# A change to a kernel

A Trainium2 kernel in raw Bass. Each change is traced through the code before it is run; then its result is given, and at the end why.

## The inputs

From the reference program:

~~~python
D_MODEL = 1024
BATCH = 1
SEQ = 1024
DEPTH = 1
DEC_BATCH = 8
DEC_SEQ = 8
PAST_LEN = 1024
PAGE_SIZE = 128
DIL_GROUPS = ((128, 1), (512, 4), (2048, 16))
N_GROUPS = 3
N_SLOTS = 8
HEAD_DIM = 64
ATT_W = N_GROUPS * N_SLOTS * HEAD_DIM
ATT_OUT = N_SLOTS * HEAD_DIM
ROPE_THETA = 10000.0
BAND_BLOCK = 128
D_CONV = D_MODEL
CONV_WIDTH = 3
PEER_HEADS = 8
PEER_N_KEYS = 128
PEER_N_EXPERTS = PEER_N_KEYS * PEER_N_KEYS
PEER_D_KEY = 256
PEER_TOPK = 16
PEER_CHUNK = 128
LN_EPS = 1e-5
DEEPNORM_ALPHA = (2.0 * DEPTH) ** 0.25
DEEPNORM_BETA = (8.0 * DEPTH) ** -0.25
N_IN = 3 * ATT_W + 3 * D_CONV + 2 * D_MODEL
NEG_INF = -1e30
kernel_name = "dilated_conv_peer_hybrid_step"
~~~

The reference program's inputs, by name, type and shape:

~~~text
x_prompt: float32 [1, 1024, 1024]
x_sample: float32 [8, 8, 1024]
cache_kv_w128: float32 [1, 8, 128, 2, 8, 64]
cache_kv_w512: float32 [1, 8, 512, 2, 8, 64]
cache_kv_w2048: float32 [1, 8, 1024, 2, 8, 64]
state_conv: float32 [1, 8, 2, 1024]
w_in: float32 [1, 1024, 9728]
conv_w: float32 [1, 3, 1024]
w_branch_attn: float32 [1, 512, 1024]
w_branch_conv: float32 [1, 1024, 1024]
w_out: float32 [1, 1024, 1024]
ln1_g: float32 [1, 1024]
ln1_b: float32 [1, 1024]
peer_w_q: float32 [1, 1024, 2048]
peer_keys_1: float32 [1, 128, 128]
peer_keys_2: float32 [1, 128, 128]
peer_u: float32 [1, 16384, 1024]
peer_v: float32 [1, 16384, 1024]
ln2_g: float32 [1, 1024]
ln2_b: float32 [1, 1024]
~~~

## The kernel

This version passes the check below. Parts that the changes do not touch are left out, as marked.

~~~python
import math
from contextlib import ExitStack
import numpy as np
import concourse.bass as bass
from concourse import mybir
from concourse.alu_op_type import AluOpType as ALU
ACT = mybir.ActivationFunctionType
F32 = mybir.dt.float32
F32R = mybir.dt.float32r
BF16 = mybir.dt.bfloat16
U32 = mybir.dt.uint32
AX = mybir.AxisListType
P = 128
D = 1024
KD = D // P
SEQ = 1024
DB, DS = 8, 8
NS = DB * DS
T = SEQ + NS
NT = (T + P - 1) // P
PT = SEQ // P
SLOTS, HD, NG = 8, 64, 3
AW = SLOTS * HD
ATT_W = NG * AW
SP = SLOTS // 2
GROUPS = ((128, 1), (512, 4), (2048, 16))
PREV = (128, 512, 1024)
CHUNKS = ((0, 384), (384, 384), (768, 320))
ALPHA = 2.0 ** 0.25
EPS = 1e-5
SCALE = HD ** -0.5
HEADS, KEYS, TOPK = 8, 128, 16
# ... lines 33 to 38 stand in the diff
    pe.matmul(out, lh, rh, start=first, stop=False)
    pe.matmul(out, lh, rl, start=False, stop=False)
    return pe.matmul(out, ll, rh, start=False, stop=last)
# ... lines 42 to 44 left out
        ps = c.enter_context(nc.psum_tensor("x_ps", [P, 2, D], F32))
# ... lines 46 to 87 left out
def prompt_attn(nc, io, k):
# ... lines 89 to 104 left out
    with ExitStack() as c:
        def sb(n, s, d=F32):
            return c.enter_context(nc.sbuf_tensor(n, s, d))
        def sem(n):
            return nc.alloc_semaphore(n)
# ... lines 110 to 114 left out
        tmp = sb("rope_tmp", [P, 2, W3])
# ... lines 116 to 120 left out
        with nc.sbuf_tensor("w_parts_k", [P, 2, KD, W3], F32R) as w2:
# ... lines 122 to 124 left out
        ps = c.enter_context(nc.psum_tensor("a_ps", [P, 8, 512], F32))
# ... lines 126 to 140 left out
        o_ready = sem("o_ready")
# ... lines 142 to 327 left out
                def turn(r, t):
                    src = qR[:, t % 2] if r == 0 else kR[:, t]
                    pe.wait_ge(rot_done, s * (2 * NT) + (r * NT + t + 1))
                    pe.wait_ge(turn_free, s * (2 * PT) + (r * PT + t + 1))
                    for g in range(NG):
                        m = pe.transpose(ps[:, 4 + t % 2, g * P:(g + 1) * P], src[:, g * P:(g + 1) * P], k["ident"][:])
                    m.then_inc(turned, 1)
# ... lines 335 to 399 left out
def sample_attn(nc, io, k):
    CT = 9
    NEW = NG * DS
# ... lines 403 to 406 left out
        def sb(n, s, d=F32):
            return c.enter_context(nc.sbuf_tensor(n, s, d))
        def sem(n):
            return nc.alloc_semaphore(n)
        C = sb("cache", [P, 2, CT, 2 * AW])
        new = sb("new", [NEW, 2, 3, AW])
# ... lines 413 to 422 left out
        ps = c.enter_context(nc.psum_tensor("b_ps", [P, 8, 512], F32))
# ... lines 424 to 438 left out
        rows = [x[0].rearrange("b r w s e -> b r (w s e)") for x in caches]
# ... lines 440 to 601 left out
            def step(b, x, more):
                scores(b, x)
                if more:
                    turn(b + 1, 1 - x)
                weigh_values(b, x, more)
# ... lines 607 to 609 left out
def conv_gates(nc, io, k):
    UNITS = (0, 2, 1, 3, 4)
    NU, NC = len(UNITS), len(CHUNKS)
    NST = 2 * DB
    CS = NST + 3
    AJ, DJ = 3 * NC, 2 * NC
    with ExitStack() as c:
        def sb(n, s, d=F32):
            return c.enter_context(nc.sbuf_tensor(n, s, d))
        def sem(n):
            return nc.alloc_semaphore(n)
        raw = sb("c_raw", [P, 2, KD, P])
        wh, wl = sb("c_wh", [P, 2, KD, P], F32R), sb("c_wl", [P, 2, KD, P], F32R)
        rows, cs, csj = sb("cs_rows", [CS, D]), sb("cs", [P, KD, CS]), sb("csj", [P, CS])
        ci, z = sb("ci", [P, T]), sb("z", [P, T])
        up, us = sb("u_prompt", [P, 2 + SEQ]), sb("u_sample", [P, DB, 2 + DS])
        gate = sb("gate", [P, 2, T])
        ulast, urows = sb("ulast", [P, KD, 2 + NST]), sb("urows", [2 + NST, D])
        ps = c.enter_context(nc.psum_tensor("c_ps", [P, 8, 512], F32))
# ... lines 629 to 769 left out
def branches(nc, io, k):
    KW = SP + KD
    NC = len(CHUNKS)
    with ExitStack() as c:
        def sb(n, s, d=F32):
            return c.enter_context(nc.sbuf_tensor(n, s, d))
        def sem(n):
            return nc.alloc_semaphore(n)
        raw = sb("r_raw", [P, KW, P])
        wh, wl = sb("r_wh", [P, 2, KW, P], F32R), sb("r_wl", [P, 2, KW, P], F32R)
        gate = sb("r_gate", [P, 2, 2, T])
# ... lines 781 to 783 left out
        ps = c.enter_context(nc.psum_tensor("r_ps", [P, 8, 512], F32))
# ... lines 785 to 788 left out
        gate_in = [sem(f"r_gate_in{x}") for x in range(2)]
# ... lines 790 to 862 left out
        def _(pe):
            pe.sem_inc(br_ready, 2 * NC)
            pe.wait_ge(att_lo, SP)
            with pe.Fori(0, KD // 2) as q:
                for x in range(2):
                    j = q * 2 + x
                    pe.wait_ge(w_lo, j + 2)
                    for y, (a, w) in enumerate(CHUNKS):
                        pe.wait_ge(br_done, j * NC + (y + 1 + NC))
                        for kk in range(SP):
                            split3(pe, ps[:, y, :w], wh[:, x, kk], wl[:, x, kk], atth[:, kk, a:a + w],
                                   attl[:, kk, a:a + w], kk == 0, kk == SP - 1)
                        for kk in range(KD):
                            o = split3(pe, ps[:, NC + y, :w], wh[:, x, SP + kk], wl[:, x, SP + kk],
# ... lines 877 to 888 stand in the diff
            return c.enter_context(nc.sbuf_tensor(f"{name}_{n}", s, F32))
        def sem(n):
            return nc.alloc_semaphore(f"{name}_{n}")
        self.gain_src, self.bias_src = gain, bias
        self.res, self.y = sb("res", [P, 2, D]), sb("y", [P, 2, D])
# ... lines 894 to 900 left out
    def load(self, sp):
        sp.dma_start(self.gain[:], self.gain_src.to_broadcast([P, D])).then_inc(self.consts, 16)
# ... lines 903 to 906 left out
    def stats(self, dve, x, n, update):
        y = self.y[:n, x]
        dve.scalar_tensor_tensor(out=y, in0=self.res[:n, x], scalar=ALPHA, in1=update, op0=ALU.mult,
                                 op1=ALU.add).then_inc(self.summed, 1)
        dve.drain()
        for a in range(2):
            dve.bn_stats(self.st[:n, x, 6 * a:6 * a + 6], y[:, 512 * a:512 * (a + 1)])
        dve.drain()
        dve.bn_aggr(self.mv[:n, x], self.st[:n, x]).then_inc(self.var_ready, 1)
# ... lines 916 to 929 left out
def mix_ln1(nc, io, k):
    WB = 4
    with ExitStack() as c:
        def sb(n, s, d=F32):
            return c.enter_context(nc.sbuf_tensor(n, s, d))
        def sem(n):
            return nc.alloc_semaphore(n)
        N = Norm(nc, c, "n1", io["ln1_g"], io["ln1_b"])
        wraw = sb("o_raw", [P, WB, D])
        wh, wl = sb("o_wh", [P, KD, D], F32R), sb("o_wl", [P, KD, D], F32R)
        raw = sb("m_raw", [P, 2, KD, P])
        mh, ml = sb("m_h", [P, 2, KD, P], F32R), sb("m_l", [P, 2, KD, P], F32R)
        ps = c.enter_context(nc.psum_tensor("m_ps", [P, 2, 2, D], F32))
# ... lines 943 to 947 left out
        h_turned, ht_hi, ht_lo = sem("h_turned"), sem("ht_hi"), sem("ht_lo")
# ... lines 949 to 960 left out
        def _(sp):
            def step(t, x, n):
# ... lines 963 to 966 left out
                if isinstance(t, int) and t == 0:
                    for kk in range(KD):
                        if kk >= WB:
                            sp.wait_ge(w_lo, kk - WB + 1)
                        sp.dma_start(wraw[:, kk % WB], io["w_out"][0, kk * P:(kk + 1) * P]).then_inc(wraw_in[kk % WB], 16)
# ... lines 972 to 974 left out
        def _(act):
            def split(t, x, n):
                act.wait_ge(tile_in[x], (t - x) * 16 + 32)
                act.wait_ge(y_ready, t + 1)
                act.activation(mh[:, x, :, :n], raw[:, x, :, :n], ACT.Copy).then_inc(m_hi, 1)
            split(0, 0, P)
            for kk in range(KD):
                act.wait_ge(wraw_in[kk % WB], 16 * (kk // WB + 1))
                act.activation(wh[:, kk], wraw[:, kk % WB], ACT.Copy).then_inc(w_hi, 1)
# ... lines 984 to 990 stand in the diff
                if not isinstance(t, int) or t:
                    turned(t - 1, 1 - x, P)
                N.root(act, t, x, n)
# ... lines 994 to 996 left out
        def _(dve):
            N.start(dve)
            dve.sem_inc(m_lo, 2)
            dve.sem_inc(ht_lo, 2)
            def split(t, x, n):
                dve.wait_ge(m_hi, t + 1)
                dve.tensor_tensor(ml[:, x, :, :n], raw[:, x, :, :n], mh[:, x, :, :n].bitcast(F32),
                                  ALU.subtract).then_inc(m_lo, 1)
            split(0, 0, P)
            for kk in range(KD):
                dve.wait_ge(w_hi, kk + 1)
# ... lines 1008 to 1016 stand in the diff
                    turned(t - 1, 1 - x, P)
                dve.wait_ge(h_stored, t + 1)
                dve.wait_ge(y_ready, t + 3)
                N.stats(dve, x, n, ps[:n, 0, x])
                N.scale(dve, t, x, n)
# ... lines 1022 to 1024 left out
        def _(pool):
            pool.sem_inc(h_stored, 2)
            pool.wait_ge(N.consts, 32)
            def step(t, x, n):
                N.affine(pool, t, x, n)
                pool.wait_ge(N.ready, t + 1)
                pool.dma_start(io["s_h"][bass.ds(t * P, n)], N.y[:n, x]).then_inc(h_out[x], 16)
                pool.wait_ge(h_out[x], (t - x) * 8 + 16)
                pool.sem_inc(h_stored, 1)
            over_tiles(pool, step)
        @block.tensor
        def _(pe):
            pe.sem_inc(y_ready, 2)
            def turn(t, x, n):
                pe.wait_ge(N.ready, t + 1)
                pe.wait_ge(ht_lo, t + 1)
                for j in range(KD):
                    m = pe.transpose(ps[:, 1, x, j * P:j * P + n], N.y[:n, x, j * P:(j + 1) * P], k["ident"][:n, :n])
                m.then_inc(h_turned, 1)
            def step(t, x, n):
                pe.wait_ge(m_lo, t + 3)
                pe.wait_ge(N.summed, t + 1)
                for a in range(2):
                    for kk in range(KD):
                        if isinstance(t, int) and t == a == 0:
                            pe.wait_ge(w_lo, kk + 1)
# ... lines 1051 to 1054 left out
                if not isinstance(t, int) or t:
                    turn(t - 1, 1 - x, P)
            over_tiles(pe, step)
# ... lines 1058 to 1064 stand in the diff
            return c.enter_context(nc.sbuf_tensor(n, s, d))
        def sem(n):
            return nc.alloc_semaphore(n)
        raw = sb("q_raw", [P, 2, KD, P])
        wh, wl = sb("q_wh", [P, 2, KD, P], F32R), sb("q_wl", [P, 2, KD, P], F32R)
# ... lines 1070 to 1082 left out
        first = sb("row_first", [P, NT, K])
# ... lines 1084 to 1086 left out
        sel = k["sel"]
        ps = c.enter_context(nc.psum_tensor("q_ps", [P, 8, 512], F32))
# ... lines 1089 to 1126 left out
        def _(act):
# ... lines 1128 to 1130 left out
            act.activation(kh[:], ps[:, 7, :2 * P].rearrange("p (x n) -> p x n", x=2), ACT.Copy).then_inc(keys_hi, 1)
            def split_w(h, x):
                act.wait_ge(raw_in[x], (h + 1) * 16)
# ... lines 1134 to 1140 stand in the diff
                        act.activation(qf[:, a:a + w], ps[:, y, :w], ACT.Copy)
                        act.activation(qh[:, x, a:a + w], ps[:, y, :w], ACT.Copy).then_inc(q_hi, 1)
                    if more:
                        split_w(h + 1, x)
            def scores(h, p):
                act.wait_ge(topped, h + 1)
                for x in range(2):
                    act.wait_ge(s_ready, h * 2 + (x + 3))
                    act.activation(s1[:, p, x, :PT], ps[:, 3:5].rearrange("p b (t n) -> p (b t) n", n=P), ACT.Copy)
                    act.activation(s1[:NS, p, x, PT], ps[:NS, 5, :P], ACT.Copy).then_inc(s_copied, 1)
# ... lines 1151 to 1165 left out
        def _(pool):
# ... lines 1167 to 1169 left out
            def split_w(h, x):
                pool.wait_ge(w_hi, h * 2 + (x + 1))
# ... lines 1172 to 1178 stand in the diff
                    if more:
                        split_w(h + 1, x)
            def look_up(h, p):
                pool.wait_ge(pos_ready, h + 1)
                pool.wait_ge(hot_free, h + 1)
                for x in range(2):
                    pool.tensor_tensor(hot[:, x], hlf[:, p, x].unsqueeze(3).to_broadcast([P, NT, K, K]),
                                       count[:].unsqueeze(1).unsqueeze(1).to_broadcast([P, NT, K, K]),
                                       ALU.subtract).then_inc(dist_ready, 1)
# ... lines 1188 to 1269 left out
        def _(pe):
# ... lines 1271 to 1273 left out
            for x in range(2):
                m = pe.transpose(ps[:, 7, x * P:(x + 1) * P], keys[:, x], k["ident"][:])
            m.then_inc(keys_turned, 1)
            pe.wait_ge(keys_lo, 1)
# ... lines 1278 to 1288 stand in the diff
                    pe.wait_ge(s_copied, h * 2 + (x + 1))
                    for t in range(NT):
                        n = rows_of(t)
                        m = split3(pe, ps[:n, 3 + t // 4, (t % 4) * P:(t % 4 + 1) * P], qh[:, x, t * P:t * P + n],
                                   ql[:, x, t * P:t * P + n], kh[:, x], kl[:, x], True, True)
                    m.then_inc(s_ready, 1)
# ... lines 1295 to 1301 stand in the diff
        def sb(n, s, d=F32):
            return c.enter_context(nc.sbuf_tensor(n, s, d))
# ... lines 1304 to 1310 stand in the diff
        ps = c.enter_context(nc.psum_tensor("g_ps", [P, 8, 512], F32))
        count_in, t_ready, t_done = sem("count_in"), sem("sel_turned"), sem("sel_copied")
# ... lines 1313 to 1324 left out
        def _(sp):
            sp.dma_start(count[:], io["c_count"]).then_inc(count_in, 16)
            sp.sem_inc(blk_free, 2)
            def step(b, x):
                sp.wait_ge(g_done, b * NGR + (NGR + RB))
                sp.dma_start(io["s_g"][b].rearrange("p i t -> p (i t)"), blk[:, x].rearrange("p i t -> p (i t)")).then_inc(blk_out[x], 16)
                sp.wait_ge(blk_out[x], (b - x) * 8 + 16)
                sp.sem_inc(blk_free, 1)
            over_blocks(sp, step)
# ... lines 1334 to 1343 stand in the diff
                    if g == 0:
                        act.wait_ge(blk_free, b + 1)
                    act.wait_ge(g_ready, b * NGR + (g + 1 + RB))
                    act.activation(blk[:, x, :, g * GT:(g + 1) * GT].rearrange("p i t -> p t i"),
                                   ps[:, g % RB].rearrange("p (t i) -> p t i", t=GT), ACT.Copy).then_inc(g_done, 1)
# ... lines 1349 to 1356 stand in the diff
                    dve.tensor_tensor(hot[:, g % RB], count[:].unsqueeze(1).unsqueeze(1).to_broadcast([P, 2, GT, P]),
                                      selT[:, 0:2, bass.ds(b * GB + g * GT, GT)].unsqueeze(3).to_broadcast([P, 2, GT, P]),
                                      ALU.is_equal).then_inc(hot_ready, 1)
# ... lines 1360 to 1366 stand in the diff
                    pool.tensor_tensor(hot[:, g % RB, 1], hot[:, g % RB, 1],
                                       selT[:, 2, bass.ds(b * GB + g * GT, GT)].unsqueeze(2).to_broadcast([P, GT, P]),
                                       ALU.mult).then_inc(hot_weighed, 1)
# ... lines 1370 to 1381 stand in the diff
                for g in range(NGR):
                    pe.wait_ge(hot_weighed, b * NGR + (g + 1))
                    pe.wait_ge(g_done, b * NGR + (g + 1))
                    for y in range(GT):
                        m = pe.matmul(ps[:, g % RB, y * P:(y + 1) * P], hot[:, g % RB, 0, y], hot[:, g % RB, 1, y],
                                      start=True, stop=True)
                    m.then_inc(g_ready, 1)
# ... lines 1389 to 1397 stand in the diff
        def sem(n):
            return nc.alloc_semaphore(n)
# ... lines 1400 to 1409 stand in the diff
        v_in = [sem(f"v_in{x}") for x in range(2)]
        gate_in = [sem(f"xg_in{x}") for x in range(2)]
        u_turned = sem("u_turned")
        u_hi, u_lo = sem("u_hi"), sem("u_lo")
        a_ready = sem("a_ready")
        gelu_done = sem("gelu_done")
        c_done = sem("c_done")
# ... lines 1417 to 1578 stand in the diff
        f_ready = sem("f_ready")
        y_out = [sem(f"y_out{x}") for x in range(2)]
        y_stored = sem("y_stored")
        block = c.enter_context(nc.Block())
# ... lines 1583 to 1598 stand in the diff
        def _(dve):
# ... lines 1600 to 1608 stand in the diff
        def _(pool):
            pool.sem_inc(y_stored, 2)
            pool.wait_ge(N.consts, 32)
            def step(t, x, n):
                N.affine(pool, t, x, n)
                pool.wait_ge(N.ready, t + 1)
# ... lines 1615 to 1633 stand in the diff
    scratch("s_qkv", (3, NG, DB, DS, AW))
    scratch("s_att", (SP, P, T))
# ... lines 1636 to 1642 stand in the diff
        done = 0
        def phase(f, *more):
            nonlocal done
            done += 1
            if done <= phases:
                f(nc, io, k, *more)
        mixer_sems = nc.snapshot_sems()
        with ExitStack() as mixer:
# ... lines 1651 to 1655 left out
            with ExitStack() as conv:
                for n in ("cvh", "cvl"):
                    k[n] = conv.enter_context(nc.sbuf_tensor(n, [P, KD, T], F32R))
# ... lines 1659 to 1674 stand in the diff
            @block.scalar
# ... lines 1676 to 1685 left out
def shape_constants():
# ... lines 1687 to 1707 left out
    new = [visible(t - np.arange(DS)[None, :], g) for g in range(NG)]
# ... lines 1709 to 1720 left out
    arrays, io = {}, {}
# ... lines 1722 to 1724 left out
        io[name] = nc.dram_tensor(f"in_{name}_dram", a.shape, _mybir.dt.from_np(a.dtype), kind="ExternalInput").ap()
    for name, a in shape_constants().items():
        arrays[f"in_{name}_dram"] = a
        io[name] = nc.dram_tensor(f"in_{name}_dram", a.shape, _mybir.dt.from_np(a.dtype), kind="ExternalInput").ap()
    for name, shape in _OUTS:
        io[name] = nc.dram_tensor(f"out_{name}_dram", shape, _mybir.dt.float32, kind="ExternalOutput").ap()
# ... lines 1731 to 1733 left out
~~~

## The check

Each version is built for the chip and then run in the instruction-level simulator with its race detector on. The run must end, and the outputs must be finite and agree with the reference within bounds. A version can fail by a data race, a semaphore race, a deadlock, NaN or inf, wrong values, a read of memory that it has not written, or a refusal by the build. The simulator fills memory that was never written with NaN and refuses most reads of bytes that still belong to an earlier tile. The race detector takes semaphore waits and drains, with what follows from them, as order. Queue order serves between TensorE's matmuls and transposes, except in the row-tile case below; on another engine it does not order a compute instruction's write after an earlier compute instruction's read, whatever the distance. It also counts as data races, when nothing orders them, two engines on one PSUM bank and 32-partition quadrant, reads included; two matmuls from different row tiles of one tiling mode into one bank and quadrant; and two Pool instructions in which different Q7 cores both read or both write the same 16 partitions, the cores being counted from each operand's start partition. A wait on an engine's compute instruction covers its earlier compute instructions. Most reads of SBUF or PSUM bytes last written under another tensor's name are refused, padding included.

## Change 1, to the kernel above

~~~diff
--- before.py
+++ after.py
@@ -33,6 +33,14 @@
 NEG = -1e30
 LOW = -3.0e38
 C_CONV = 3 * ATT_W
+GTILES = 4
+TA = GTILES * P
+TB = T - TA
+HCHUNKS = ((0, TA), (TA, TB // 2), (TA + TB // 2, TB // 2))
+def h_cols(k, which, kk, a, n):
+    if a < TA:
+        return k["hA" + which][:, kk, a:a + n]
+    return k["hB" + which][:, kk, a - TA:a - TA + n]
 def rows_of(t):
     return min(P, T - P * t)
 def split3(pe, out, lh, ll, rh, rl, first, last):
@@ -877,12 +885,8 @@
                                        k["cvh"][:, kk, a:a + w], k["cvl"][:, kk, a:a + w], kk == 0, kk == KD - 1)
                         o.then_inc(br_ready, 1)
 def over_tiles(eng, step):
-    step(0, 0, P)
-    with eng.Fori(0, (NT - 3) // 2) as q:
-        step(q * 2 + 1, 1, P)
-        step(q * 2 + 2, 0, P)
-    step(NT - 2, (NT - 2) % 2, P)
-    step(NT - 1, (NT - 1) % 2, NS)
+    for t in range(NT):
+        step(t, t % 2, rows_of(t))
 class Norm:
     def __init__(self, nc, c, name, gain, bias):
         def sb(n, s):
@@ -984,7 +988,7 @@
             act.wait_ge(N.eps_ready, 1)
             def turned(t, x, n):
                 act.wait_ge(h_turned, t + 1)
-                act.activation(k["hTh"][:, :, bass.ds(t * P, n)],
+                act.activation(h_cols(k, "h", slice(None), t * P, n),
                                ps[:, 1, x].rearrange("p (j n) -> p j n", j=KD)[:, :, :n], ACT.Copy).then_inc(ht_hi, 1)
             def step(t, x, n):
                 split_next(split, t, x)
@@ -1008,9 +1012,9 @@
                 dve.tensor_tensor(wl[:, kk], wraw[:, kk % WB], wh[:, kk].bitcast(F32), ALU.subtract).then_inc(w_lo, 1)
             def turned(t, x, n):
                 dve.wait_ge(ht_hi, t + 1)
-                at = bass.ds(t * P, n)
-                dve.tensor_tensor(k["hTl"][:, :, at], ps[:, 1, x].rearrange("p (j n) -> p j n", j=KD)[:, :, :n],
-                                  k["hTh"][:, :, at].bitcast(F32), ALU.subtract).then_inc(ht_lo, 1)
+                dve.tensor_tensor(h_cols(k, "l", slice(None), t * P, n),
+                                  ps[:, 1, x].rearrange("p (j n) -> p j n", j=KD)[:, :, :n],
+                                  h_cols(k, "h", slice(None), t * P, n).bitcast(F32), ALU.subtract).then_inc(ht_lo, 1)
             def step(t, x, n):
                 split_next(split, t, x)
                 if not isinstance(t, int) or t:
@@ -1058,7 +1062,7 @@
             turn(NT - 1, (NT - 1) % 2, NS)
 def retrieve(nc, io, k):
     K = TOPK
-    NC = len(CHUNKS)
+    NC = len(HCHUNKS)
     NU = 2 * HEADS
     with ExitStack() as c:
         def sb(n, s, d=F32):
@@ -1134,7 +1138,7 @@
                 act.activation(wh[:, x], raw[:, x], ACT.Copy).then_inc(w_hi, 1)
             def queries(h, more=True):
                 for x in range(2):
-                    for y, (a, w) in enumerate(CHUNKS):
+                    for y, (a, w) in enumerate(HCHUNKS):
                         act.wait_ge(q_ready, h * (2 * NC) + (x * NC + y + 1 + 2 * NC))
                         act.wait_ge(s_ready, h * 2 + (x + 1))
                         act.wait_ge(q_lo, h * (2 * NC) + (x * NC + y + 1))
@@ -1172,7 +1176,7 @@
                 pool.tensor_tensor(wl[:, x], raw[:, x], wh[:, x].bitcast(F32), ALU.subtract).then_inc(w_lo, 1)
             def queries(h, more=True):
                 for x in range(2):
-                    for y, (a, w) in enumerate(CHUNKS):
+                    for y, (a, w) in enumerate(HCHUNKS):
                         pool.wait_ge(q_hi, h * (2 * NC) + (x * NC + y + 1 + NC))
                         pool.tensor_tensor(ql[:, x, a:a + w], qf[:, a:a + w], qh[:, x, a:a + w].bitcast(F32),
                                            ALU.subtract).then_inc(q_lo, 1)
@@ -1278,11 +1282,11 @@
             with pe.Fori(0, HEADS) as h:
                 for x in range(2):
                     pe.wait_ge(w_lo, h * 2 + (x + 3))
-                    for y, (a, w) in enumerate(CHUNKS):
+                    for y, (a, w) in enumerate(HCHUNKS):
                         pe.wait_ge(q_hi, h * (2 * NC) + (x * NC + y + 1))
                         for kk in range(KD):
-                            m = split3(pe, ps[:, y, :w], wh[:, x, kk], wl[:, x, kk], k["hTh"][:, kk, a:a + w],
-                                       k["hTl"][:, kk, a:a + w], kk == 0, kk == KD - 1)
+                            m = split3(pe, ps[:, y, :w], wh[:, x, kk], wl[:, x, kk], h_cols(k, "h", kk, a, w),
+                                       h_cols(k, "l", kk, a, w), kk == 0, kk == KD - 1)
                         m.then_inc(q_ready, 1)
                 for x in range(2):
                     pe.wait_ge(q_lo, h * (2 * NC) + ((x + 2) * NC))
@@ -1295,7 +1299,9 @@
 GB = 64
 GT = 4
 def build_gates(nc, io, k):
-    NB = T // GB
+    NB = TB // GB
+    TILES = range(GTILES, NT)
+    NTB = len(TILES)
     NGR = GB // GT
     RB = 4
     with ExitStack() as c:
@@ -1304,7 +1310,8 @@
         def sem(n):
             return nc.alloc_semaphore(n)
         sel = k["sel"]
-        selT = sb("selT", [P, 3, T])
+        selT = sb("selT", [P, 3, TB])
+        eidf = sb("eid_f", [P, GTILES, P])
         count = sb("count", [P, P])
         hot = sb("hot", [P, RB, 2, GT, P])
         blk = sb("gate_block", [P, 2, P, GB])
@@ -1334,10 +1341,10 @@
         @block.scalar
         def _(act):
             act.sem_inc(g_done, RB)
-            for t in range(NT):
+            for y, t in enumerate(TILES):
                 n = rows_of(t)
-                act.wait_ge(t_ready, t + 1)
-                act.activation(selT[:, :, t * P:t * P + n], ps[:, 4 + t % 2, :3 * P].rearrange("p (w n) -> p w n", w=3)[:, :, :n],
+                act.wait_ge(t_ready, y + 1)
+                act.activation(selT[:, :, y * P:y * P + n], ps[:, 4 + y % 2, :3 * P].rearrange("p (w n) -> p w n", w=3)[:, :, :n],
                                ACT.Copy).then_inc(t_done, 1)
             def step(b, x):
                 for g in range(NGR):
@@ -1349,8 +1356,13 @@
             over_blocks(act, step)
         @block.vector
         def _(dve):
+            dve.scalar_tensor_tensor(out=eidf[:], in0=sel[:, 0, :GTILES], scalar=float(KEYS), in1=sel[:, 1, :GTILES],
+                                     op0=ALU.mult, op1=ALU.add)
+            dve.tensor_copy(k["gsel"][:], sel[:, 2, :GTILES])
+            dve.drain()
+            dve.tensor_copy(k["eid"][:], eidf[:])
             dve.wait_ge(count_in, 16)
-            dve.wait_ge(t_done, NT)
+            dve.wait_ge(t_done, NTB)
             def step(b, x):
                 for g in range(NGR):
                     dve.wait_ge(g_ready, b * NGR + (g + 1))
@@ -1360,7 +1372,7 @@
             over_blocks(dve, step)
         @block.gpsimd
         def _(pool):
-            pool.wait_ge(t_done, NT)
+            pool.wait_ge(t_done, NTB)
             def step(b, x):
                 for g in range(NGR):
                     pool.wait_ge(hot_ready, b * NGR + (g + 1))
@@ -1370,12 +1382,12 @@
             over_blocks(pool, step)
         @block.tensor
         def _(pe):
-            for t in range(NT):
+            for y, t in enumerate(TILES):
                 n = rows_of(t)
-                if t >= 2:
-                    pe.wait_ge(t_done, t - 1)
+                if y >= 2:
+                    pe.wait_ge(t_done, y - 1)
                 for w in range(3):
-                    m = pe.transpose(ps[:, 4 + t % 2, w * P:w * P + n], sel[:n, w, t], k["ident"][:n, :n])
+                    m = pe.transpose(ps[:, 4 + y % 2, w * P:w * P + n], sel[:n, w, t], k["ident"][:n, :n])
                 m.then_inc(t_ready, 1)
             pe.sem_inc(g_ready, RB)
             def step(b, x):
@@ -1389,9 +1401,12 @@
             over_blocks(pe, step)
 def experts(nc, io, k):
     NPAIR = KEYS // 2
-    NB = T // GB
-    NC = len(CHUNKS)
-    HD2 = KD // 2
+    NB = TB // GB
+    CW = TB // 2
+    HB = 8
+    NHB = GTILES * P // HB
+    TAIL = 2
+    RING = 6
     with ExitStack() as c:
         def sb(n, s, d=F32):
             return c.enter_context(nc.sbuf_tensor(n, s, d))
@@ -1400,10 +1415,15 @@
         uraw, vraw = sb("u_raw", [P, 2, D]), sb("v_raw", [P, 2, D])
         uh, ul = sb("u_h", [P, KD, P], F32R), sb("u_l", [P, KD, P], F32R)
         vh, vl = sb("v_h", [P, 2, D], F32R), sb("v_l", [P, 2, D], F32R)
-        ch, cl = sb("coef_h", [P, 4, T], F32R), sb("coef_l", [P, 4, T], F32R)
+        ch, cl = sb("coef_h", [P, 4, TB], F32R), sb("coef_l", [P, 4, TB], F32R)
         gate = sb("x_gate", [P, 2, NB, 2, GB])
-        tmp = sb("x_tmp", [P, 2, T])
+        tmp = sb("x_tmp", [P, 2, TB])
         acc = k["acc"]
+        urow, vrow = sb("u_row", [P, RING, D]), sb("v_row", [P, RING, D])
+        hrow, frow = sb("h_row", [P, 2, D]), sb("f_row", [P, 2, D])
+        dots, gelud, coef = sb("dots", [P, 2, HB]), sb("gelud", [P, 2, HB]), sb("g_coef", [P, 2, HB])
+        eid = k["eid"][:].rearrange("p t c -> p (t c)")
+        gsel = k["gsel"][:].rearrange("p t c -> p (t c)")
         ps = c.enter_context(nc.psum_tensor("e_ps", [P, 8, 512], F32))
         psT = ps[:, 0:2].rearrange("p b n -> p (b n)")
         u_in = [sem(f"u_in{x}") for x in range(2)]
@@ -1417,162 +1437,258 @@
         v_hi, v_lo = sem("v_hi"), sem("v_lo")
         o_ready = sem("xo_ready")
         o_added = sem("o_added")
+        urow_in = [sem(f"urow_in{x}") for x in range(RING)]
+        vrow_in = [sem(f"vrow_in{x}") for x in range(RING)]
+        hrow_in = [sem(f"hrow_in{x}") for x in range(2)]
+        dotted, weighed = sem("dotted"), sem("weighed")
+        row_gelu, row_coef = sem("row_gelu"), sem("row_coef")
+        f_out = [sem(f"f_out{x}") for x in range(2)]
         block = c.enter_context(nc.Block())
         u_view = io["peer_u"][0].rearrange("(p i) d -> i p d", i=KEYS)
         v_view = io["peer_v"][0].rearrange("(p i) d -> i p d", i=KEYS)
         g_view = io["s_g"].rearrange("b p (i w) t -> i p b (w t)", w=2)
-        def over_pairs(eng, step):
-            step(0, 0, False)
-            with eng.Fori(0, (NPAIR - 2) // 2) as q:
-                step(q * 2 + 1, 1, True)
-                step(q * 2 + 2, 0, True)
-            step(NPAIR - 1, 1, True)
+        def spans_of(p):
+            return (2 * p, 2 * p + 1) if p < TAIL else (p + TAIL,)
         @block.sync
         def _(sp):
-            def step(p, x, values):
+            def load_h(t):
+                if t >= 2:
+                    sp.wait_ge(dotted, P * (t - 1))
+                sp.dma_start(hrow[:, t % 2], io["s_h"][t * P:(t + 1) * P]).then_inc(hrow_in[t % 2], 16)
+            def store_f(t):
+                sp.wait_ge(weighed, P * (t + 1))
+                sp.dma_start(io["s_f"][t * P:(t + 1) * P], frow[:, t % 2]).then_inc(f_out[t % 2], 16)
+            load_h(0)
+            load_h(1)
+            for p in range(NPAIR):
                 for w in range(2):
-                    sp.wait_ge(u_turned, p * 2 + (w + 1))
-                    sp.dma_start(uraw[:, w], u_view[p * 2 + w]).then_inc(u_in[w], 16)
-                sp.wait_ge(c_done, p * 2 + 2)
-                sp.dma_start(gate[:, x].rearrange("p b w t -> p b (w t)"), g_view[p]).then_inc(gate_in[x], 16)
+                    e = 2 * p + w
+                    if e >= 2:
+                        sp.wait_ge(u_turned, e - 1)
+                    sp.dma_start(uraw[:, w], u_view[e]).then_inc(u_in[w], 16)
+                if p >= 2:
+                    sp.wait_ge(c_done, 2 * (p - 1))
+                sp.dma_start(gate[:, p % 2].rearrange("p b w t -> p b (w t)"), g_view[p]).then_inc(gate_in[p % 2], 16)
                 for w in range(2):
-                    sp.wait_ge(v_lo, p * 2 + (w + 1))
-                    sp.dma_start(vraw[:, w], v_view[p * 2 + w]).then_inc(v_in[w], 16)
-            over_pairs(sp, step)
+                    if p >= 1:
+                        sp.wait_ge(v_lo, 2 * (p - 1) + w + 1)
+                    sp.dma_start(vraw[:, w], v_view[2 * p + w]).then_inc(v_in[w], 16)
+                t, at = divmod(p, NPAIR // GTILES)
+                if at == 4 and 1 <= t < GTILES - 1:
+                    load_h(t + 1)
+                if at == 4 and t >= 1:
+                    store_f(t - 1)
+            store_f(GTILES - 1)
+            for x in range(2):
+                sp.wait_ge(f_out[x], 16 * (GTILES // 2))
         @block.scalar
         def _(act):
-            act.sem_inc(gelu_done, NC)
             def split_u(e):
-                act.wait_ge(u_turned, e + 3)
-                act.wait_ge(a_ready, e * NC + NC)
+                act.wait_ge(u_turned, e + 1)
+                if e >= 1:
+                    act.wait_ge(a_ready, e)
                 act.activation(uh[:], psT.rearrange("p (k n) -> p k n", k=KD), ACT.Copy).then_inc(u_hi, 1)
-            def gelu(e, w):
-                for y, (a, n) in enumerate(CHUNKS):
-                    act.wait_ge(a_ready, e * NC + (y + 1 + NC))
-                    if y == 0:
-                        act.wait_ge(c_done, e + 3)
-                    act.activation(tmp[:, w, a:a + n], ps[:, 2 + y, :n], ACT.Gelu).then_inc(gelu_done, 1)
+            def gelu(e):
+                act.wait_ge(a_ready, e + 1)
+                if e >= 2:
+                    act.wait_ge(c_done, e - 1)
+                act.activation(tmp[:, e % 2].rearrange("p (y n) -> p y n", y=2), ps[:, 2:4, :CW],
+                               ACT.Gelu).then_inc(gelu_done, 1)
             def split_v(p):
-                act.wait_ge(o_ready, (p + 1) * (KD * NC))
+                if p >= 1:
+                    act.wait_ge(o_ready, KD * p)
                 for w in range(2):
-                    act.wait_ge(v_in[w], (p + 1) * 16)
+                    act.wait_ge(v_in[w], 16 * (p + 1))
                     act.activation(vh[:, w], vraw[:, w], ACT.Copy).then_inc(v_hi, 1)
-            def step(p, x, values):
-                for w in range(2):
-                    if w == 0 and values:
-                        split_v(p - 1)
-                    gelu(p * 2 + w, w)
-                    if not (isinstance(p, int) and p * 2 + w == KEYS - 1):
-                        split_u(p * 2 + w + 1)
+            def gelu_rows(s):
+                act.wait_ge(dotted, HB * (s + 1))
+                if s >= 2:
+                    act.wait_ge(row_coef, s - 1)
+                act.activation(gelud[:, s % 2], dots[:, s % 2], ACT.Gelu).then_inc(row_gelu, 1)
             split_u(0)
-            over_pairs(act, step)
+            for p in range(NPAIR):
+                if p >= 1:
+                    split_v(p - 1)
+                gelu(2 * p)
+                split_u(2 * p + 1)
+                for s in (*spans_of(p - 1)[-1:], *spans_of(p)[:-1]) if p else spans_of(0)[:-1]:
+                    if s < NHB:
+                        gelu_rows(s)
+                gelu(2 * p + 1)
+                if p < NPAIR - 1:
+                    split_u(2 * p + 2)
             split_v(NPAIR - 1)
         @block.gpsimd
         def _(pool):
-            pool.sem_inc(c_done, 4)
-            def step(p, x, values):
+            def coefs(e):
+                p, w = divmod(e, 2)
+                s = 2 * (p % 2) + w
+                if w == 0:
+                    pool.wait_ge(gate_in[p % 2], 16 * (p // 2 + 1))
+                pool.wait_ge(gelu_done, e + 1)
+                if p >= 2:
+                    pool.wait_ge(o_ready, KD * (p - 1))
+                t3 = tmp[:, w].rearrange("p (b t) -> p b t", t=GB)
+                pool.tensor_tensor(t3, t3, gate[:, p % 2, :, w], ALU.mult)
+                pool.drain()
+                pool.tensor_copy(ch[:, s], tmp[:, w])
+                pool.drain()
+                pool.tensor_tensor(cl[:, s], tmp[:, w], ch[:, s].bitcast(F32), ALU.subtract).then_inc(c_done, 1)
+            def fetch_u(r):
+                if r >= RING:
+                    pool.wait_ge(dotted, r - RING + 1)
+                pool.indirect_dma_start(urow[:, r % RING], None, io["peer_u"][0],
+                                        bass.IndirectOffsetOnAxis(ap=eid[:, r:r + 1], axis=0)).then_inc(urow_in[r % RING], 16)
+            def fetch_v(r):
+                if r >= RING:
+                    pool.wait_ge(weighed, r - RING + 1)
+                pool.indirect_dma_start(vrow[:, r % RING], None, io["peer_v"][0],
+                                        bass.IndirectOffsetOnAxis(ap=eid[:, r:r + 1], axis=0)).then_inc(vrow_in[r % RING], 16)
+            def fetch(s, half):
+                for x in range(half * HB // 2, (half + 1) * HB // 2):
+                    if s < NHB:
+                        fetch_u(s * HB + x)
+                    if s >= TAIL:
+                        fetch_v((s - TAIL) * HB + x)
+            for p in range(NPAIR):
+                *first, last = spans_of(p)
+                for s in first:
+                    fetch(s, 0)
+                    fetch(s, 1)
                 for w in range(2):
-                    e, s = p * 2 + w, 2 * x + w
-                    if w == 0:
-                        pool.wait_ge(gate_in[x], (p - x) * 8 + 16)
-                    pool.wait_ge(gelu_done, e * NC + 2 * NC)
-                    if values:
-                        pool.wait_ge(o_ready, p * (KD * NC))
-                    t3 = tmp[:, w].rearrange("p (b t) -> p b t", t=GB)
-                    pool.tensor_tensor(t3, t3, gate[:, x, :, w], ALU.mult)
-                    pool.drain()
-                    pool.tensor_copy(ch[:, s], tmp[:, w])
-                    pool.drain()
-                    pool.tensor_tensor(cl[:, s], tmp[:, w], ch[:, s].bitcast(F32), ALU.subtract).then_inc(c_done, 1)
-            over_pairs(pool, step)
+                    fetch(last, w)
+                    coefs(2 * p + w)
         @block.vector
         def _(dve):
-            dve.memset(acc[:], 0.0)
-            dve.sem_inc(u_lo, 1)
-            dve.sem_inc(v_lo, 2)
-            dve.sem_inc(o_added, NC)
             def split_u(e):
                 dve.wait_ge(u_hi, e + 1)
                 dve.tensor_tensor(ul[:], psT.rearrange("p (k n) -> p k n", k=KD), uh[:].bitcast(F32),
                                   ALU.subtract).then_inc(u_lo, 1)
-            def split_v(p):
-                for w in range(2):
-                    dve.wait_ge(v_hi, p * 2 + (w + 1))
-                    dve.tensor_tensor(vl[:, w], vraw[:, w], vh[:, w].bitcast(F32), ALU.subtract).then_inc(v_lo, 1)
-            def add(p, ds):
-                for d in ds:
-                    for y, (a, n) in enumerate(CHUNKS):
-                        dve.wait_ge(o_ready, p * (KD * NC) + (d * NC + y + 1 + KD * NC))
-                        dve.tensor_tensor(acc[:, d, a:a + n], ps[:, 5 + y, :n], acc[:, d, a:a + n],
-                                          ALU.add).then_inc(o_added, 1)
-            def step(p, x, values):
-                for w in range(2):
-                    d = w * HD2
-                    if w == 0 and values:
-                        split_v(p - 1)
-                    if values:
-                        add(p - 1, [d])
-                    if not (isinstance(p, int) and p * 2 + w == KEYS - 1):
-                        split_u(p * 2 + w + 1)
-                    if values:
-                        add(p - 1, [d + 1])
-                    if values:
-                        add(p - 1, [d + 2, d + 3])
+            def split_v(p, w):
+                dve.wait_ge(v_hi, 2 * p + w + 1)
+                dve.tensor_tensor(vl[:, w], vraw[:, w], vh[:, w].bitcast(F32), ALU.subtract).then_inc(v_lo, 1)
+            def add(p, d):
+                out = acc[:, d].rearrange("p (y n) -> p y n", y=2)
+                new = ps[:, 4 + 2 * (d % 2):6 + 2 * (d % 2), :CW]
+                dve.wait_ge(o_ready, KD * p + d + 1)
+                if p == 0:
+                    dve.tensor_copy(out, new).then_inc(o_added, 1)
+                else:
+                    dve.tensor_tensor(out, new, out, ALU.add).then_inc(o_added, 1)
+            def dot(s, x):
+                r, t = s * HB + x, s * HB // P
+                if r % P == 0:
+                    dve.wait_ge(hrow_in[t % 2], 16 * (t // 2 + 1))
+                if x == 0 and s >= 2:
+                    dve.wait_ge(row_gelu, s - 1)
+                dve.wait_ge(urow_in[r % RING], 16 * (r // RING + 1))
+                dve.tensor_tensor_reduce(urow[:, r % RING], urow[:, r % RING], hrow[:, t % 2], 1.0, 0.0, ALU.mult, ALU.add,
+                                         dots[:, s % 2, x:x + 1]).then_inc(dotted, 1)
+            def weigh(s, x):
+                r, t = s * HB + x, s * HB // P
+                f = frow[:, t % 2]
+                dve.wait_ge(vrow_in[r % RING], 16 * (r // RING + 1))
+                if r % P == 0:
+                    if t >= 2:
+                        dve.wait_ge(f_out[t % 2], 16 * (t // 2))
+                    dve.tensor_scalar(f, vrow[:, r % RING], coef[:, s % 2, x:x + 1], None, ALU.mult).then_inc(weighed, 1)
+                else:
+                    dve.scalar_tensor_tensor(out=f, in0=vrow[:, r % RING], scalar=coef[:, s % 2, x:x + 1], in1=f,
+                                             op0=ALU.mult, op1=ALU.add).then_inc(weighed, 1)
+            def weights(s):
+                dve.wait_ge(row_gelu, s + 1)
+                dve.tensor_tensor(coef[:, s % 2], gelud[:, s % 2], gsel[:, s * HB:(s + 1) * HB],
+                                  ALU.mult).then_inc(row_coef, 1)
+            def rows(s, a, b):
+                for x in range(a, b):
+                    if s < NHB:
+                        dot(s, x)
+                    if s >= TAIL:
+                        dve.drain()
+                        weigh(s - TAIL, x)
+                if b == HB and 1 <= s <= NHB:
+                    weights(s - 1)
             split_u(0)
-            over_pairs(dve, step)
-            split_v(NPAIR - 1)
-            add(NPAIR - 1, range(KD))
+            for p in range(NPAIR):
+                *first, last = spans_of(p)
+                for s in first:
+                    rows(s, 0, HB)
+                if p >= 1:
+                    split_v(p - 1, 0)
+                    split_v(p - 1, 1)
+                rows(last, 0, 1)
+                if p >= 1:
+                    add(p - 1, 0)
+                split_u(2 * p + 1)
+                for d in (1, 2, 3):
+                    if p >= 1:
+                        add(p - 1, d)
+                    if d > 1:
+                        rows(last, d - 1, d)
+                rows(last, 3, 6)
+                if p >= 1:
+                    add(p - 1, 4)
+                if p < NPAIR - 1:
+                    split_u(2 * p + 2)
+                for d in (5, 6, 7):
+                    if p >= 1:
+                        add(p - 1, d)
+                    if d > 5:
+                        rows(last, d, d + 1)
+            for w in range(2):
+                split_v(NPAIR - 1, w)
+            for d in range(KD):
+                add(NPAIR - 1, d)
         @block.tensor
         def _(pe):
-            pe.sem_inc(u_turned, 2)
-            pe.sem_inc(a_ready, NC)
-            pe.sem_inc(o_ready, KD * NC)
-            def turn(e, w, p):
-                pe.wait_ge(u_in[w], (p + 1) * 16)
-                pe.wait_ge(u_lo, e + 1)
+            def turn(e):
+                pe.wait_ge(u_in[e % 2], 16 * (e // 2 + 1))
+                if e >= 1:
+                    pe.wait_ge(u_lo, e)
                 for j in range(KD):
-                    m = pe.transpose(psT[:, j * P:(j + 1) * P], uraw[:, w, j * P:(j + 1) * P], k["ident"][:])
+                    m = pe.transpose(psT[:, j * P:(j + 1) * P], uraw[:, e % 2, j * P:(j + 1) * P], k["ident"][:])
                 m.then_inc(u_turned, 1)
             def activations(e):
-                pe.wait_ge(u_lo, e + 2)
-                for y, (a, n) in enumerate(CHUNKS):
-                    pe.wait_ge(gelu_done, e * NC + (y + 1))
+                pe.wait_ge(u_lo, e + 1)
+                if e >= 1:
+                    pe.wait_ge(gelu_done, e)
+                for y in range(2):
                     for kk in range(KD):
-                        m = split3(pe, ps[:, 2 + y, :n], uh[:, kk], ul[:, kk], k["hTh"][:, kk, a:a + n],
-                                   k["hTl"][:, kk, a:a + n], kk == 0, kk == KD - 1)
-                    m.then_inc(a_ready, 1)
-            def values(p, x, half):
+                        m = split3(pe, ps[:, 2 + y, :CW], uh[:, kk], ul[:, kk], k["hBh"][:, kk, y * CW:(y + 1) * CW],
+                                   k["hBl"][:, kk, y * CW:(y + 1) * CW], kk == 0, kk == KD - 1)
+                m.then_inc(a_ready, 1)
+            def values(p, half):
                 if half == 0:
-                    pe.wait_ge(v_lo, p * 2 + 4)
-                    pe.wait_ge(c_done, p * 2 + 6)
-                for d in range(half * HD2, (half + 1) * HD2):
-                    for y, (a, n) in enumerate(CHUNKS):
-                        pe.wait_ge(o_added, p * (KD * NC) + (d * NC + y + 1))
+                    pe.wait_ge(v_lo, 2 * p + 2)
+                    pe.wait_ge(c_done, 2 * p + 2)
+                for d in range(half * KD // 2, (half + 1) * KD // 2):
+                    if p * KD + d >= 2:
+                        pe.wait_ge(o_added, p * KD + d - 1)
+                    for y in range(2):
                         for w in range(2):
-                            s = 2 * x + w
-                            m = split3(pe, ps[:, 5 + y, :n], vh[:, w, d * P:(d + 1) * P], vl[:, w, d * P:(d + 1) * P],
-                                       ch[:, s, a:a + n], cl[:, s, a:a + n], w == 0, w == 1)
-                        m.then_inc(o_ready, 1)
-            turn(0, 0, 0)
-            def step(p, x, vals):
+                            s = 2 * (p % 2) + w
+                            m = split3(pe, ps[:, 4 + 2 * (d % 2) + y, :CW], vh[:, w, d * P:(d + 1) * P],
+                                       vl[:, w, d * P:(d + 1) * P], ch[:, s, y * CW:(y + 1) * CW],
+                                       cl[:, s, y * CW:(y + 1) * CW], w == 0, w == 1)
+                    m.then_inc(o_ready, 1)
+            turn(0)
+            for p in range(NPAIR):
                 for w in range(2):
-                    e = p * 2 + w
+                    e = 2 * p + w
                     activations(e)
-                    if w == 0:
-                        turn(e + 1, 1, p)
-                    elif not (isinstance(p, int) and p == NPAIR - 1):
-                        turn(e + 1, 0, p + 1)
-                    if vals:
-                        values(p - 1, 1 - x, w)
-            over_pairs(pe, step)
-            values(NPAIR - 1, 1, 0)
-            values(NPAIR - 1, 1, 1)
+                    if e < KEYS - 1:
+                        turn(e + 1)
+                    if p >= 1:
+                        values(p - 1, w)
+            values(NPAIR - 1, 0)
+            values(NPAIR - 1, 1)
 def ln2_out(nc, io, k):
     with ExitStack() as c:
         def sem(n):
             return nc.alloc_semaphore(n)
         N = Norm(nc, c, "n2", io["ln2_g"], io["ln2_b"])
         stage = c.enter_context(nc.sbuf_tensor("f_stage", [P, 2, KD, P], F32))
+        frow = c.enter_context(nc.sbuf_tensor("f_in_row", [P, 2, D], F32))
         ps = c.enter_context(nc.psum_tensor("f_ps", [P, 2, D], F32))
         h_in = [sem(f"h_in{x}") for x in range(2)]
         staged = sem("staged")
@@ -1583,16 +1699,22 @@
         @block.sync
         def _(sp):
             N.load(sp)
-            def step(t, x, n):
+            for t in range(NT):
+                x, n = t % 2, rows_of(t)
                 sp.wait_ge(N.summed, t + 1)
-                sp.dma_start(N.res[:n, x], io["s_h"][bass.ds(t * P, n)]).then_inc(h_in[x], 16)
-            over_tiles(sp, step)
+                sp.dma_start(N.res[:n, x], io["s_h"][t * P:t * P + n]).then_inc(h_in[x], 16)
+                if t < GTILES:
+                    sp.dma_start(frow[:n, x], io["s_f"][t * P:t * P + n]).then_inc(h_in[x], 16)
+        def loaded(t):
+            return sum(2 if u < GTILES else 1 for u in range(t % 2, t + 1, 2))
         @block.scalar
         def _(act):
             act.wait_ge(N.eps_ready, 1)
             def step(t, x, n):
-                act.wait_ge(f_ready, t + 1)
-                act.activation(stage[:, x, :, :n], k["acc"][:, :, bass.ds(t * P, n)], ACT.Copy).then_inc(staged, 1)
+                if t >= GTILES:
+                    if t >= GTILES + 2:
+                        act.wait_ge(f_ready, t - GTILES - 1)
+                    act.activation(stage[:, x, :, :n], k["acc"][:, :, t * P - TA:t * P - TA + n], ACT.Copy).then_inc(staged, 1)
                 N.root(act, t, x, n)
             over_tiles(act, step)
         @block.vector
@@ -1600,9 +1722,10 @@
             N.start(dve)
             def step(t, x, n):
                 dve.wait_ge(y_stored, t + 1)
-                dve.wait_ge(h_in[x], (t - x) * 8 + 16)
-                dve.wait_ge(f_ready, t + 3)
-                N.stats(dve, x, n, ps[:n, x])
+                dve.wait_ge(h_in[x], 16 * loaded(t))
+                if t >= GTILES:
+                    dve.wait_ge(f_ready, t - GTILES + 1)
+                N.stats(dve, x, n, ps[:n, x] if t >= GTILES else frow[:n, x])
                 N.scale(dve, t, x, n)
             over_tiles(dve, step)
         @block.gpsimd
@@ -1615,19 +1738,18 @@
                 dst = io["o_y_prompt"][0].rearrange("(t p) d -> t p d", p=P)[t] if n == P else \
                     io["o_y_sample"].rearrange("b s d -> (b s) d")
                 pool.dma_start(dst, N.y[:n, x]).then_inc(y_out[x], 16)
-                pool.wait_ge(y_out[x], (t - x) * 8 + 16)
+                pool.wait_ge(y_out[x], 16 * (t // 2 + 1))
                 pool.sem_inc(y_stored, 1)
             over_tiles(pool, step)
         @block.tensor
         def _(pe):
-            pe.sem_inc(f_ready, 2)
-            def step(t, x, n):
-                pe.wait_ge(staged, t + 1)
+            for t in range(GTILES, NT):
+                x, n = t % 2, rows_of(t)
+                pe.wait_ge(staged, t - GTILES + 1)
                 pe.wait_ge(N.summed, t + 1)
                 for j in range(KD):
                     m = pe.transpose(ps[:n, x, j * P:(j + 1) * P], stage[:, x, j, :n], k["ident"][:])
                 m.then_inc(f_ready, 1)
-            over_tiles(pe, step)
 def program(nc, io, phases=99):
     def scratch(name, shape):
         io[name] = nc.dram_tensor(name, shape, F32).ap()
@@ -1636,7 +1758,8 @@
     scratch("s_gate", (2, KD, P, T))
     scratch("s_merged", (KD, P, T))
     scratch("s_h", (T, D))
-    scratch("s_g", ((T + GB - 1) // GB, P, KEYS, GB))
+    scratch("s_g", (TB // GB, P, KEYS, GB))
+    scratch("s_f", (TA, D))
     with ExitStack() as c:
         k = {"ident": c.enter_context(nc.sbuf_tensor("ident", [P, P], F32)),
              "cache_moved": c.enter_context(nc.semaphore("cache_moved"))}
@@ -1659,16 +1782,20 @@
                 phase(conv_gates)
                 phase(branches)
         with ExitStack() as peer:
-            for n in ("hTh", "hTl"):
-                k[n] = peer.enter_context(nc.sbuf_tensor(n, [P, KD, T], F32R))
-            phase(mix_ln1)
-            nc.clear_and_free_semaphores(nc.allocated_since(mixer_sems))
-            nc.all_engine_barrier()
+            for n in ("hBh", "hBl"):
+                k[n] = peer.enter_context(nc.sbuf_tensor(n, [P, KD, TB], F32R))
+            k["eid"] = peer.enter_context(nc.sbuf_tensor("eid", [P, GTILES, P], U32))
+            k["gsel"] = peer.enter_context(nc.sbuf_tensor("gsel", [P, GTILES, P], F32))
             with ExitStack() as ret:
+                for n in ("hAh", "hAl"):
+                    k[n] = ret.enter_context(nc.sbuf_tensor(n, [P, KD, TA], F32R))
+                phase(mix_ln1)
+                nc.clear_and_free_semaphores(nc.allocated_since(mixer_sems))
+                nc.all_engine_barrier()
                 k["sel"] = ret.enter_context(nc.sbuf_tensor("sel", [P, 3, NT, P], F32))
                 phase(retrieve)
                 phase(build_gates)
-            k["acc"] = peer.enter_context(nc.sbuf_tensor("acc", [P, KD, T], F32))
+            k["acc"] = peer.enter_context(nc.sbuf_tensor("acc", [P, KD, TB], F32))
             phase(experts)
             phase(ln2_out)
         with nc.Block() as block:
~~~

### Trace

1. The diff in order:
- Constants: GTILES=4, TA=512, TB=1088-512=576, HCHUNKS=(0,512),(512,288),(800,288), and `h_cols` choosing hA or hB.
- `over_tiles`: unrolled in Python, always integer t.
- mix_ln1 `turned` on ACT and DVE: targets hA/hB.
- retrieve: NC from HCHUNKS, PSUM banks 0-2 with widths 512/288/288.
- build_gates: tiles 4..8 only, selT 576 wide, new eidf; DVE writes eid and gsel.
- experts: unrolled; dense path for 576 tokens, gathered path for 512 (urow, vrow, hrow, frow, dots, gelud, coef, new semaphores, bank 4 moved from the activations to the values).
- ln2_out: frow, h_in counts, f_ready/staged re-based.
- program: s_g with 9 blocks, s_f, hB/eid/gsel in `peer`, hA in `ret`, acc 576 wide.

2. `h_cols`: a tile start t*128 below 512 goes to hA, and tiles 4..8 go to hB at 0..512 (the last 64 wide, ending at 576). HCHUNKS never straddle 512. A 512-column fp32 output fills exactly one 2 KiB bank, which the Trainium skill's PSUM page gives as one matmul's limit. NC stays 3, so the seeded counts hold.

3. `over_tiles`: do integer t values break a body? `if not isinstance(t, int) or t` skips only t=0; `t == a == 0` selects only the first tile. `split_next` is left out; it already received 0, 7 and 8 as integers. Nothing printed breaks.

4. Space. mix_ln1: hA+hB 69632, eid+gsel 4096, wraw 16384, wh+wl 65536, raw 8192, mh+ml 16384, Norm res/y 16384 and gain/bias about 8192, ident 512: 205312 bytes against about 208 KiB, small Norm tiles aside. experts: uraw/vraw 16384, uh/ul 8192, vh/vl 16384, ch/cl 18432, gate 9216, tmp 4608, urow/vrow 49152, hrow/frow 16384, small tiles 192, hB 36864, eid/gsel 4096, acc 18432, ident 512: 198848. Both fit. retrieve grows by 4096; its total cannot be formed.

5. build_gates: y=0..4 uses bank 4+y%2, and `t_done >= y-1` frees the bank of y-2. selT columns run to 576. NB=9 is odd as 17 was; `over_blocks` itself is left out. eid = sel0*128+sel1 agrees with the matmul of hot 0 against hot 1 and with "(p i) d". eidf is drained before the U32 copy, so that read is ordered. sel is a retrieve output, written under its own name.

6. experts, dense semaphores without seeds. turn(e) waits `u_lo >= e`; split_u(e) on ACT waits u_turned e+1 and a_ready e, so uh/ul are free. activations(e) waits gelu_done e, so banks 2-3 are free. values at d waits `o_added >= p*KD+d-1`, meaning the add of d-2 is done; banks 4-5 and 6-7 alternate. Widths are 288. tmp waits c_done e-1; ch slot s waits o_ready 8(p-1), which is values(p-2). gate waits c_done 2(p-1). uraw waits u_turned e-1. Each count is exact.

7. Gathered spans: p=0 gives (0,1), p=1 gives (2,3), then p+2, reaching 65 at p=63. NHB=64, so dots cover 0..63 and weighs cover s-2=0..63. ACT gelu_rows: p=0 does 0; p=1 does 1,2; p=2 does 3; p=62 does 63; p=63 would do 64 and skips. Complete.

8. Is a DVE hazard left without order? `weigh` reads and writes frow each row, but `dve.drain()` precedes every weigh. weights(s) writes coef at the end of rows(s+1); the first reader is weigh(s,0) in rows(s+2) after a drain. Its overwrite of weigh(s-2)'s coef follows drains in rows(s+1). For s=0 and s=1 no earlier reader exists. acc: add(p,d) follows add(p-1,d) with drains between; for the last pair, add(62,7) is followed by rows(65,7,8), which drains before add(63,0). The skill's VectorE page warns that a same-engine read-after-write needs more than queue order; these drains supply it.

9. Ring: fetch r waits `dotted >= r-5`, which counts dot r-6, the previous user. urow_in is per slot, so 16*(r//6+1) is reached by that slot's DMAs alone. vrow likewise. dots slot s%2: dot waits row_gelu s-1, i.e. gelu_rows(s-2). gelud waits row_coef s-1. hrow tile 2 waits dotted 128. frow tile 2 waits f_out 16.

10. Deadlock, p=0: DVE rows(0) needs r=0..7; Pool fetches 6 freely and r=6 on dotted 1. Pool fetch(1,0) waits dotted 3..6, then coefs(0) waits gelu(0), which needs only u_lo 1. DVE then does dot 8, split_u(1), dots 9..13; r=12,13 come after coefs(0). split_u(2) needs ACT past gelu_rows(0) (dotted 8, met) and gelu(1). It advances.

11. p=1: rows(2) ends with weights(1), needing gelu_rows(1), which needs dotted 16 (met), split_v(0), gelu(2) (u_lo 3, met) and split_u(3) (turn(3), ahead of values(0,0) on PE). PE values(0,0) needs v_lo 2 after rows(2), and c_done 2, met at p=0. No cycle.

12. Middle p: x=3 is fetched in half 0, x=4 after coefs(2p), which needs gelu(2p), hence u_lo 2p+1 from the previous pair. add(p-1,4) needs activations(2p+1) and turn(2p+2), fed by SP after split_v(p-1) and by split_u(2p+1), both earlier on DVE. SP at p=20 waits weighed 128, supplied by rows(17) at p=15; at p=36 load_h(3) waits dotted 256. Last: split_v(63) waits o_ready 504, with all adds of 62 available. Final f_out waits are 32 each.

13. Values: row r uses eid[:, r] with t=r//128, token = partition; duplicates of one expert add up linearly as in the dense gate. s_f gets all four tiles.

14. ln2_out: `loaded` gives t=0:32, t=2:64, t=4:80, t=8:112, matching two DMAs for tiles 0-3 and one afterwards. frow reuse is covered by N.summed; since seeds sit in Norm.start (left out), the count matches the passing use for res. stage t=6 waits f_ready 1; ps slot waits N.summed t+1. acc columns end at 576.

15. Weighing: the riskiest new access is the in-place frow accumulation on DVE with coef from the same engine, closed by `dve.drain()` before each `weigh`. The interleaved five-engine schedule advances in first, middle and last trips. No printed line gives a failure; residual risk lies in the unseen retrieve space, `split_next` and the new gather instruction. Forecast: it passes.

Verdict before the run: it passes the check (chance of passing: 80 in 100).

### Result

The version passed the check. It also gave the right result on a Trainium2 chip.

## Why change 1 passed

A near version deadlocked:

~~~text
DeadlockException: Deadlock detected!
simulate(): machine quiescent with 14 timeline(s) still parked — deadlock:
  Core 0: DVE waits for ACT, ACT waits for DVE.
  The program has branches, so an instruction said to be still to come may never run.
  Core 0: DVE is stuck at I-17008 (TensorTensor, kernel.py:1568): u_hi (Sem140) is 2 and must be >= 3. ACT I-10668 (Activation, kernel.py:1490) would add 1, but comes 3 instructions after I-10663, where ACT is stuck; 125 more instructions would add to it.
  Core 0: ACT is stuck at I-10663 (Activation, kernel.py:1507): d
~~~

From that version to this one:

~~~diff
--- before.py
+++ after.py
@@ -1512,9 +1512,6 @@
                 gelu(2 * p)
                 split_u(2 * p + 1)
-                for s in (spans_of(p - 1) if p >= TAIL else ()):
-                    if TAIL < s < NHB:
-                        gelu_rows(s)
-                if p < TAIL:
-                    for s in spans_of(p):
+                for s in (*spans_of(p - 1)[-1:], *spans_of(p)[:-1]) if p else spans_of(0)[:-1]:
+                    if s < NHB:
                         gelu_rows(s)
                 gelu(2 * p + 1)
~~~

The fragile point is where ACT takes its row gelu. ACT runs `split_u(1)`, the `gelu_rows` loop, `gelu(1)`, then `split_u(2)`. DVE's own `split_u(2)` stands inside a half-finished span: `rows(0, 0, HB)` gives 8 dots, and `rows(last, 0, 1)` through `rows(last, 3, 6)` give 6 more, so `dotted` is 14 there.

The near version ran `gelu_rows` over all of `spans_of(0)`, that is 0 and 1. `gelu_rows(1)` needs `HB * (s + 1)` = 16. ACT cannot reach the `u_hi` increment of `split_u(2)`, and DVE cannot issue dots 14 and 15 before it. The message fits: `u_hi` is 2 and must be 3, with ACT stuck shortly before. ACT's awaited semaphore is cut off after "d"; `dotted` is likely.

The passing line takes `spans_of(0)[:-1]` at p=0, only span 0, which needs 8. At p=1 it takes span 1 (16, already met) and span 2 (24, all issued before that pair's first DVE `split_u`). From p=2 it takes only the previous pair's last span. The rule comes from the code's waits and the message: ACT must not wait on dots that DVE issues behind a `split_u` fed by ACT later.

The trace in hindsight. The forecast was right, and step 10 decided it: "`split_u(2)` needs ACT past `gelu_rows(0)` (`dotted` 8, met)". That is the place where the near version needed 16 with 14 available. Step 7 listed the spans per pair correctly, and step 11 counted the 16 at p=1, but not the 24. The space sums of 205312 and 198848 bytes recount the same. Steps 3, 4, 5 and 14 leaned on left-out lines (`split_next`, retrieve's total, `over_blocks`, `Norm`); the result settles these doubts, and the one in step 15 about the gather, for this version.

To carry over. When two engines interleave two streams and feed each other, count at each wait how many increments the other engine has issued before its own next wait on this engine, and do so in the first trips, where a pair handles two spans instead of one.
